# A change to a kernel

A Trainium2 kernel in raw Bass. Each change is traced through the code before it is run; then its result is given, and at the end why.

## The inputs

From the reference program:

~~~python
D_MODEL = 1024
BATCH = 1
SEQ = 1024
DEPTH = 1
DEC_BATCH = 8
DEC_SEQ = 4
PAST_LEN = 512
PAGE_SIZE = 128
HEAD_DIM = 64
A_HEADS = 8
A_WIDTH = A_HEADS * HEAD_DIM
CHUNK = 128
B_HEADS = 8
B_KV_HEADS = 4
B_WIDTH = B_HEADS * HEAD_DIM
KV_WIDTH = B_KV_HEADS * HEAD_DIM
MIX_WIDTH = A_WIDTH + B_WIDTH
IDX_HEADS = 4
IDX_DIM = 64
TOPK_MAX = 256
Q_BLOCK = 128
ROPE_THETA = 500000.0
ROT_DIM = HEAD_DIM // 4
ATTN_SCALE = HEAD_DIM ** -0.5
N_GROUPS = 4
EXPERTS_PER_GROUP = 8
N_EXPERTS = N_GROUPS * EXPERTS_PER_GROUP
TOP_K_EXPERTS = 2
D_EXPERT = 512
DEEPNORM_ALPHA = (2.0 * DEPTH) ** 0.25
DEEPNORM_BETA = (8.0 * DEPTH) ** -0.25
LN_EPS = 1e-5
S_AU = A_WIDTH
S_AV = S_AU + A_WIDTH
S_Q = S_AV + B_WIDTH
S_K = S_Q + KV_WIDTH
S_V = S_K + KV_WIDTH
S_QI = S_V + IDX_HEADS * IDX_DIM
S_KI = S_QI + IDX_DIM
IN_WIDTH = S_KI + IDX_HEADS
IN_SPLITS = (S_AU, S_AV, S_Q, S_K, S_V, S_QI, S_KI)
kernel_name = 'hymba_gmlp_dsa_hmoe_step'
~~~

The reference program's inputs, by name, type and shape:

~~~text
x_prompt: float32 [1, 1024, 1024]
x_sample: float32 [8, 4, 1024]
cache_k: float32 [1, 40, 128, 4, 64]
cache_v: float32 [1, 40, 128, 4, 64]
cache_kidx: float32 [1, 40, 128, 64]
page_table: int32 [8, 4]
c_prompt: float32 [1, 1024]
c_sample: float32 [8, 1024]
w_ada: float32 [1, 1024, 6144]
b_ada: float32 [1, 6144]
w_in: float32 [1, 1024, 2372]
a_ln_g: float32 [1, 8, 64]
a_ln_b: float32 [1, 8, 64]
w_spatial: float32 [1, 8, 128, 128]
b_spatial: float32 [1, 8, 128]
w_out: float32 [1, 1024, 1024]
ln1_g: float32 [1, 1024]
ln1_b: float32 [1, 1024]
w_group_router: float32 [1, 1024, 4]
w_expert_router: float32 [1, 1024, 4, 8]
w_gate: float32 [1, 32, 1024, 512]
w_up: float32 [1, 32, 1024, 512]
w_down: float32 [1, 32, 512, 1024]
ln2_g: float32 [1, 1024]
ln2_b: float32 [1, 1024]
~~~

## The kernel

This version passes the check below. Parts that the changes do not touch are left out, as marked.

~~~python
from contextlib import ExitStack
import numpy as np
import concourse.bass as bass
from concourse import mybir
F32 = mybir.dt.float32
I32 = mybir.dt.int32
U32 = mybir.dt.uint32
ALU = mybir.AluOpType
ACT = mybir.ActivationFunctionType
AX = mybir.AxisListType.X
P = 128
D = 1024
DC = D // P
SEQ = 1024
SEQS, DSEQ = 8, 4
NS = SEQS * DSEQ
TILES = SEQ // P
TOK = SEQ + NS
HD = 64
AH = 8
QH, KVH, IH = 8, 4, 4
PAST, PAGE = 512, 128
NPG = PAST // PAGE
# ... lines 24 to 27 left out
NE = NG * EPG
DE = 512
ALPHA = 2.0 ** 0.25
EPS = 1e-5
NEG_MASK = -1.0e30
NEG_INADM = -3.0e38
NEG_TAKEN = -3.4e38
MAXEXTRA = (2 * TOK) // P
SLOTS = NE + MAXEXTRA
# ... lines 37 to 40 left out
def rows(t):
    return P if t < TILES else NS
# ... lines 43 to 83 left out
    return at, np.concatenate(parts, axis=1)
def step_kernel(nc, a, outs):
# ... lines 86 to 98 left out
    mod_dram = nc.dram_tensor("mod_dram", (1 + SEQS, 6 * D), F32).ap()
    x1_dram = nc.dram_tensor("x1_dram", (TOK, D), F32).ap()
    h2_dram = nc.dram_tensor("h2_dram", (TOK, D), F32).ap()
    ys_dram = nc.dram_tensor("ys_dram", (SLOTS * P, D), F32).ap()
    with ExitStack() as keep, ExitStack() as tail:
        def sb(ctx, name, shape, dt=F32):
            return ctx.enter_context(nc.sbuf_tensor(name, shape, dt))
        def sem(ctx, name):
            return ctx.enter_context(nc.semaphore(name))
        psum = keep.enter_context(nc.psum_tensor("psum", [P, 8 * 512], F32))
        bank = [psum[:, 512 * i:512 * (i + 1)] for i in range(8)]
# ... lines 110 to 113 left out
        def c(name, r=P):
            n, w = at[name]
            return consts[0][0:r, n:n + w] if n < early else consts[1][0:r, n - early:n - early + w]
# ... lines 117 to 126 left out
        with ExitStack() as ctx:
# ... lines 128 to 251 left out
            with nc.Block() as block:
# ... lines 253 to 337 left out
                def _(pool):
                    g = nc.gpsimd
                    count = [0]
                    def then(ins):
                        count[0] += 1
                        ins.then_inc(poolc, 1)
                        pool.wait_ge(poolc, count[0])
# ... lines 345 to 367 left out
                    def head_sums(dst, x, r):
                        half = HD // 2
# ... lines 370 to 375 left out
                    def gate(t):
# ... lines 377 to 409 left out
                        then(g.tensor_tensor(var, var, c("minushalf", r)[:, 0:AH], ALU.pow))
# ... lines 411 to 506 left out
                def _(act):
# ... lines 508 to 530 left out
                    for kind, t, i in STEPS:
# ... lines 532 to 534 left out
                        elif kind == "group":
# ... lines 536 to 538 left out
                            src = bank[2 + n % 3][0:r, 0:w]
# ... lines 540 to 558 left out
                        elif kind == "post":
# ... lines 560 to 564 left out
                            dst = qiT[:, :, :] if t < TILES else qi_s[:, :, :]
# ... lines 566 to 589 left out
                def _(dve):
                    v = nc.vector
                    count = [0]
                    def then(ins):
                        count[0] += 1
                        ins.then_inc(dvec, 1)
                        dve.wait_ge(dvec, count[0])
# ... lines 597 to 606 left out
                    for kind, t, i in STEPS:
# ... lines 608 to 661 left out
                        elif kind == "ada":
# ... lines 663 to 665 left out
                                dve.wait_ge(s_modst2[n % 2], 16 * (n // 2 - 2))
                            half = slice(n % 2 * 512, (n % 2 + 1) * 512)
# ... lines 668 to 673 stand in the diff
            prob = sb(ctx, "prob", [P, 3, SEQ])
# ... lines 675 to 680 left out
            zero = sb(ctx, "zero", [P, D])
# ... lines 682 to 717 left out
            BTRN = {k: n for n, k in enumerate(BTR)}
# ... lines 719 to 724 stand in the diff
                                     zero[:, :]).then_inc(b_fill, 16)
                    sp.wait_ge(b_fill, 16 * MAXEXTRA)
                @block.gpsimd
                def _(pool):
                    g = nc.gpsimd
                    g.memset(zero[:, :], 0.0).then_inc(b_zero, 1)
                    g.memset(qz[:, :, :, :], 0.0).then_inc(b_z, 1)
                    pool.wait_ge(b_z, 1)
                    for t in range(TILES):
                        if t >= 2:
                            pool.wait_ge(b_trf, BTRN[("q", t - 2, 1)] + 1)
                        dst = qz[:, t % 2, :, :].rearrange("p (j b i) w -> p j b i w", j=2, b=2)
                        src = q_nat[:, t, :].rearrange("p (j b i w) -> p j b i w", j=2, b=2, i=2)
                        for b in range(2):
                            g.tensor_copy(dst[:, :, b, :, b * HD:(b + 1) * HD], src[:, :, b, :, :]).then_inc(b_qz, 1)
# ... lines 740 to 787 left out
                def _(act):
# ... lines 789 to 793 left out
                    for kind, m in ORDER:
# ... lines 795 to 801 left out
                        elif kind == "pT":
# ... lines 803 to 805 left out
                            s.activation(prob[:, m % 3, 0:keys], prob[:, m % 3, 0:keys], ACT.Exp, bias=nmx[:, m:m + 1],
                                         scale=HD ** -0.5, accum_out=den[:, m:m + 1]).then_inc(b_exp, 1)
# ... lines 808 to 814 left out
                def _(dve):
# ... lines 816 to 820 left out
                    for m in range(len(ITEMS) + 1):
                        if m < len(ITEMS):
# ... lines 823 to 828 left out
                            src = psum[:, 512 * (2 + 2 * (m % 2)):512 * (2 + 2 * (m % 2)) + keys]
                            v.tensor_tensor_reduce(out=prob[:, m % 3, 0:keys], in0=src, in1=(bias[:, bias_at[t]:bias_at[t] + keys] if t >= 2 else causal[:, t * P:t * P + keys]),
                                                   scale=1.0, scalar=NEG_TAKEN, op0=ALU.add, op1=ALU.max,
# ... lines 832 to 834 left out
                        if m >= 1:
# ... lines 836 to 843 left out
                            if h == QH - 1:
# ... lines 845 to 851 left out
                                v.tensor_tensor(o_nat[:, t % 2, :].rearrange("p (h d) -> p h d", h=QH),
                                                bank[6 + t % 2].rearrange("p (h d) -> p h d", h=QH),
# ... lines 854 to 863 stand in the diff
            isel = sb(ctx, "isel", [HD, SEQS, P])
# ... lines 865 to 871 left out
            pn = sb(ctx, "pn", [P, 2, NS])
# ... lines 873 to 880 stand in the diff
            c_tre = sem(ctx, "c_tre")
# ... lines 882 to 890 left out
            CTR = [("q", 0, 0)] + [(k, s, j) for s in range(SEQS) for k, j in (("ki", 0), ("k", 0), ("k", 1))]
# ... lines 892 to 906 stand in the diff
                    g.memset(qzs[:, :, :], 0.0).then_inc(c_qz, 1)
                    pool.wait_ge(c_qz, 1)
                    dst = qzs[:, :, :].rearrange("p (j b i) w -> p j b i w", j=2, b=2)
                    src = q_nat[0:NS, TILES, :].rearrange("p (j b i w) -> p j b i w", j=2, b=2, i=2)
                    for b in range(2):
                        g.tensor_copy(dst[:, :, b, :, b * HD:(b + 1) * HD], src[:, :, b, :, :]).then_inc(c_qz, 1)
                @block.tensor
                def _(pe):
# ... lines 915 to 924 left out
                    for i in range(3):
                        pe.wait_ge(c_pg[i], 16 * SEQS * NPG)
# ... lines 927 to 963 left out
                def _(act):
# ... lines 965 to 983 left out
                    for j in range(2):
                        act.wait_ge(c_o, j + 1)
                        for hh in range(4):
                            src, dst = HD * (hh // 2), HD * (hh % 2)
# ... lines 988 to 991 left out
                def _(dve):
                    v = nc.vector
                    count = [0]
                    def then(ins):
                        count[0] += 1
                        ins.then_inc(c_dve, 1)
                        dve.wait_ge(c_dve, count[0])
                    def cols(name, r):
                        return c(name, r).rearrange("p (s n) -> p s n", s=SEQS)
                    for h in range(IH):
                        v.tensor_tensor(isel[:, :, h * NS:(h + 1) * NS], qi_s[:, h:h + 1, :].to_broadcast([HD, SEQS, NS]),
                                        cols("seqcol", HD), ALU.mult).then_inc(c_sel, 1)
                        v.tensor_copy(wrow[h * NS:(h + 1) * NS, :], w_i[0:NS, TILES, h:h + 1]).then_inc(c_dve, 1)
# ... lines 1005 to 1012 left out
                    v.tensor_scalar(relw[:, PAST:L], bank[3][:, 0:DSEQ], 0.0, wrow[:, 0:1], ALU.max, ALU.mult).then_inc(c_w, 1)
# ... lines 1014 to 1023 left out
                    for j in range(2):
                        v.tensor_tensor(pr[:, j, 0:PAST], bank[4 + j], sc[:, 0:PAST], ALU.add)
                        then(v.tensor_tensor(pr[:, j, PAST:L], bank[6 + j][:, 0:DSEQ], sc[:, PAST:L], ALU.add))
                        then(v.tensor_reduce(st[:, j, 0:1], pr[:, j, :], AX, ALU.max))
                        v.tensor_scalar(st[:, j, 1:2], st[:, j, 0:1], -HD ** -0.5, None, ALU.mult).then_inc(c_nmx, 1)
                    for j in range(2):
                        dve.wait_ge(c_exp, j + 1)
                        then(v.reciprocal(st[:, j, 3:4], st[:, j, 2:3]))
                        then(v.tensor_scalar(pr[:, j, :], pr[:, j, :], st[:, j, 3:4], None, ALU.mult))
                        v.tensor_tensor(pn[:, j, :].rearrange("p (s n) -> p s n", s=SEQS),
# ... lines 1034 to 1039 stand in the diff
            z = sb(ctx, "z", [P, 2, D])
            h2 = sb(ctx, "h2", [P, 2, D])
            h2T = sb(ctx, "h2T", [P, DC, P])
            vec = {n: sb(ctx, n, [P, D]) for n in ("gate1", "shift2", "scale2", "ln1_g", "ln1_b")}
            rw = sb(ctx, "rw", [P, DC, NG + NE])
            stat = sb(ctx, "stat", [P, 2, 2, 6])
            mv = sb(ctx, "mv", [P, 2, 2])
# ... lines 1047 to 1064 left out
            with nc.Block() as block:
# ... lines 1066 to 1125 left out
                def _(act):
                    for t in range(TA):
                        r = rows(t)
                        for j in range(2):
                            act.wait_ge(d_trf, 2 * t + j + 1)
                            if t >= 1:
                                act.wait_ge(d_lg, t)
                            nc.scalar.activation(h2T[:, 4 * j:4 * j + 4, 0:r], bank[j].rearrange("p (k r) -> p k r", k=4)[:, :, 0:r],
                                                 ACT.Copy).then_inc(d_tre, 1)
                        act.wait_ge(d_lg, t + 1)
                        nc.scalar.activation(logit[0:r, t, :], bank[6][0:r, 0:NG + NE], ACT.Copy).then_inc(d_lge, 1)
# ... lines 1137 to 1144 left out
                        g.tensor_tensor(mv[0:r, b, 1:2], mv[0:r, b, 1:2], c("minushalf", r)[:, 0:1], ALU.pow).then_inc(d_rs, 1)
# ... lines 1146 to 1155 left out
                def _(dve):
                    v = nc.vector
                    count = [0]
                    def then(ins):
                        count[0] += 1
                        ins.then_inc(d_dve, 1)
                        dve.wait_ge(d_dve, count[0])
                    v.memset(logit[:, TILES, :], 0.0).then_inc(d_dve, 1)
                    count[0] += 1
                    for t in range(TA):
# ... lines 1166 to 1178 left out
                        v.bn_aggr(mv[0:r, b, :], stat[0:r, b, :, :]).then_inc(d_mv, 1)
                        dve.wait_ge(d_rs, t + 1)
                        then(v.tensor_scalar(zz, zz, mv[0:r, b, 0:1], mv[0:r, b, 1:2], ALU.subtract, ALU.mult))
                        then(v.tensor_tensor(zz, zz, vec["ln1_g"][0:r, :], ALU.mult))
                        v.tensor_tensor(zz, zz, vec["ln1_b"][0:r, :], ALU.add).then_inc(d_x1, 1)
        tail.close()
        consts.append(sb(keep, "const_r", [P, table.shape[1] - early]))
        vec2 = {n: sb(keep, "v2" + n, [P, D]) for n in ("gate2", "ln2_g", "ln2_b")}
        g_v = sem(keep, "g_v")
        weight = sb(keep, "weight", [P, 2, TILES + 1])
# ... lines 1189 to 1194 stand in the diff
            gmax, gsum, gw = sb(ctx, "gmax", R), sb(ctx, "gsum", R), sb(ctx, "gw", R)
            gs, ohg, gpri = t3("gs", NG), t3("ohg", NG), t3("gpri", NG)
# ... lines 1197 to 1208 left out
            extra = sb(ctx, "extra", [P, NE])
# ... lines 1210 to 1228 left out
            DV = {}
            with nc.Block() as block:
# ... lines 1231 to 1236 stand in the diff
                    count = [0]
                    dve.wait_ge(e_const, 16)
                    def then(ins):
                        count[0] += 1
                        ins.then_inc(e_dve, 1)
                        dve.wait_ge(e_dve, count[0])
                    def bc(x, *shape):
                        return x.to_broadcast(list(shape))
# ... lines 1245 to 1318 left out
                def _(act):
                    act.wait_ge(e_dve, DV["gs"])
                    nc.scalar.activation(gs[:, :, :], gs[:, :, :], ACT.Exp).then_inc(e_exp, 1)
                    act.wait_ge(e_dve, DV["ex"])
                    nc.scalar.activation(ex[:, :], ex[:, :], ACT.Exp).then_inc(e_exp, 1)
                @block.tensor
                def _(pe):
                    pe.wait_ge(e_m, 1)
                    m = msum[:, :, :].rearrange("p t e -> p (t e)")
                    nc.tensor.matmul(bank[2][:, 0:TA * NE], c("before"), m, start=True, stop=True).then_inc(e_pre, 1)
                    nc.tensor.matmul(bank[3][:, 0:TA * NE], c("ones"), m, start=True, stop=True).then_inc(e_pre, 1)
                    for n in range(2 * TA):
                        pe.wait_ge(e_one, 2 * n + 2)
# ... lines 1332 to 1352 stand in the diff
            f_xv = sem(ctx, "f_xv")
            f_g = sem(ctx, "f_g")
            f_u = sem(ctx, "f_u")
            f_silu = sem(ctx, "f_silu")
            f_hid = sem(ctx, "f_hid")
            f_th = sem(ctx, "f_th")
            f_ht = sem(ctx, "f_ht")
            f_d = sem(ctx, "f_d")
# ... lines 1361 to 1366 stand in the diff
                step(2, 0, 1)
                with eng.Fori(1, (NE - 2) // 2) as i:
                    step(2 * i + 1, 1, i)
                    step(2 * i + 2, 0, i + 1)
# ... lines 1371 to 1377 stand in the diff
            def up_mm(b):
                for k in range(DC):
                    last = nc.tensor.matmul(bank[3], xgT[:, b, k, :], wu[:, b, k, :], start=(k == 0), stop=(k == DC - 1))
                return last
            def down_mm(b):
                for half in range(2):
                    for k in range(KD):
                        last = nc.tensor.matmul(bank[4 + half], hidT[:, b, k, :], wd[:, b, k, half * 512:(half + 1) * 512],
                                                start=(k == 0), stop=(k == KD - 1))
                return last
            def x_transposes(b):
                x = xg[:, b, :].rearrange("p (m k) -> p k m", k=DC)
                for k in range(DC):
                    last = nc.tensor.transpose(bank[1 if k < 4 else 7][:, (k % 4) * P:(k % 4 + 1) * P], x[:, k, :], c("ident"))
                return last
            def hid_transposes(b):
                h = hid[:, b, :].rearrange("p (m k) -> p k m", k=KD)
                for k in range(KD):
                    last = nc.tensor.transpose(bank[0][:, k * P:(k + 1) * P], h[:, k, :], c("ident"))
                return last
# ... lines 1398 to 1409 stand in the diff
                            for n, w, used in (("g", wg, f_g), ("u", wu, f_u), ("d", wd, f_d)):
# ... lines 1411 to 1416 stand in the diff
                        if e >= 2:
# ... lines 1418 to 1423 stand in the diff
                    x_transposes(0).then_inc(f_tx, 1)
                    def step(e, b, half):
                        pe.wait_ge(f_xa, e + 1)
                        pe.wait_ge(f_xv, e + 1)
                        pe.wait_ge(f_w["g"][b], 16 * (half + 1))
                        if at_least(e, 1):
                            pe.wait_ge(f_silu, e)
                        gate_mm(b).then_inc(f_g, 1)
                        if at_least(e, 1):
                            pe.wait_ge(f_hid, e)
                            hid_transposes(1 - b).then_inc(f_th, 1)
                        pe.wait_ge(f_w["u"][b], 16 * (half + 1))
                        up_mm(b).then_inc(f_u, 1)
                        if not (type(e) is int and e == NE - 1):
                            pe.wait_ge(f_x[1 - b], 16 * (half + 1 + b))
                            x_transposes(1 - b).then_inc(f_tx, 1)
                        if at_least(e, 1):
                            down(e, 1 - b, half + (b - 1))
                    def down(e, b, half):
                        pe.wait_ge(f_ht, e)
                        pe.wait_ge(f_w["d"][b], 16 * (half + 1))
                        if type(e) is not int or e >= 2:
                            pe.wait_ge(f_ya, e - 1)
                            pe.wait_ge(f_yv, e - 1)
                        down_mm(b).then_inc(f_d, 1)
                    steps(pe, step)
# ... lines 1450 to 1455 stand in the diff
                    def x_part(e, b):
                        act.wait_ge(f_tx, e + 1)
                        s.activation(xgT[:, b, 0:4, :], bank[1], ACT.Copy).then_inc(f_xa, 1)
                    def hid_part(e, b):
                        act.wait_ge(f_th, e)
                        s.activation(hidT[:, b, :, :], bank[0], ACT.Copy).then_inc(f_ht, 1)
                    def y_part(e, b, half):
                        act.wait_ge(f_d, e)
                        if type(e) is not int or e >= 3:
                            act.wait_ge(f_st[b], 16 * half)
                        s.activation(yy[:, b, 0:512], bank[4], ACT.Copy).then_inc(f_ya, 1)
                        act.wait_ge(f_ya, e)
                        act.wait_ge(f_yv, e)
                        dst = ys_v[e - 1] if type(e) is int else ys_v[bass.ds(e - 1, 1), :, :].rearrange("e p n -> p (e n)")
                        act.dma_start(dst, yy[:, b, :]).then_inc(f_st[b], 16)
                    x_part(0, 0)
                    def step(e, b, half):
                        act.wait_ge(f_g, e + 1)
                        s.activation(silu[:, b, :], bank[2], ACT.Silu).then_inc(f_silu, 1)
                        if at_least(e, 1):
                            hid_part(e, 1 - b)
                        if not (type(e) is int and e == NE - 1):
                            x_part(e + 1, 1 - b)
                        if at_least(e, 1):
                            y_part(e, 1 - b, half + b - 1)
                    steps(act, step)
                    hid_part(NE, 1)
# ... lines 1483 to 1488 stand in the diff
                    def x_part(e, b):
                        dve.wait_ge(f_tx, e + 1)
                        v.tensor_copy(xgT[:, b, 4:8, :], bank[7]).then_inc(f_xv, 1)
                    def y_part(e, b, half):
                        dve.wait_ge(f_d, e)
                        if type(e) is not int or e >= 3:
                            dve.wait_ge(f_st[b], 16 * half)
                        v.tensor_copy(yy[:, b, 512:1024], bank[5]).then_inc(f_yv, 1)
                    x_part(0, 0)
                    def step(e, b, half):
                        dve.wait_ge(f_silu, e + 1)
                        dve.wait_ge(f_u, e + 1)
                        v.tensor_tensor(hid[:, b, :], silu[:, b, :], bank[3], ALU.mult).then_inc(f_hid, 1)
                        if not (type(e) is int and e == NE - 1):
                            x_part(e + 1, 1 - b)
                        if at_least(e, 1):
# ... lines 1505 to 1651 stand in the diff
                    count = [0]
                    def then(ins):
# ... lines 1654 to 1679 stand in the diff
_OUTS = [(1, SEQ, D), (SEQS, DSEQ, D), (1, 1, SEQ, KVH, HD), (1, 1, SEQ, KVH, HD), (1, 1, SEQ, HD),
         (1, SEQS, DSEQ, KVH, HD), (1, SEQS, DSEQ, KVH, HD), (1, SEQS, DSEQ, HD), (1, SEQS, DSEQ, AH, HD)]
# ... lines 1682 to 1695 left out
~~~

## The check

Each version is built for the chip and then run in the instruction-level simulator with its race detector on. The run must end, and the outputs must be finite and agree with the reference within bounds. A version can fail by a data race, a semaphore race, a deadlock, NaN or inf, wrong values, a read of memory that it has not written, or a refusal by the build. The simulator fills memory that was never written with NaN and refuses most reads of bytes that still belong to an earlier tile. The race detector takes semaphore waits and drains, with what follows from them, as order. Queue order serves between TensorE's matmuls and transposes, except in the row-tile case below; on another engine it does not order a compute instruction's write after an earlier compute instruction's read, whatever the distance. It also counts as data races, when nothing orders them, two engines on one PSUM bank and 32-partition quadrant, reads included; two matmuls from different row tiles of one tiling mode into one bank and quadrant; and two Pool instructions in which different Q7 cores both read or both write the same 16 partitions, the cores being counted from each operand's start partition. A wait on an engine's compute instruction covers its earlier compute instructions. Most reads of SBUF or PSUM bytes last written under another tensor's name are refused, padding included.

## Change 1, to the kernel above

~~~diff
--- before.py
+++ after.py
@@ -668,6 +668,13 @@
                             v.scalar_tensor_tensor(out=x_nat[0:1 + SEQS, 0, half], in0=bank[2 + n % 2][0:1 + SEQS, :],
                                                    scalar=1.0 if CH[n] in (2, 3, 8, 9) else 0.0, in1=x_nat[0:1 + SEQS, 1, half],
                                                    op0=ALU.add, op1=ALU.add).then_inc(s_modn2, 1)
+        pages = tail.enter_context(ExitStack())
+        pt = sb(pages, "pt", [1, SEQS * NPG], I32)
+        ki_pg = sb(pages, "ki_pg", [P, SEQS * NPG, HD])
+        k_pg = sb(pages, "k_pg", [P, SEQS * NPG, KVH * HD])
+        v_pg = sb(pages, "v_pg", [P, SEQS * NPG, KVH * HD])
+        c_pt = sem(pages, "c_pt")
+        c_pg = [sem(pages, f"c_pg{i}") for i in range(3)]
         with ExitStack() as ctx:
             qz = sb(ctx, "qz", [P, 2, QH, P])
             qzT = sb(ctx, "qzT", [P, 2, QH, P])
@@ -719,6 +726,13 @@
             with nc.Block() as block:
                 @block.sync
                 def _(sp):
+                    sp.dma_start(pt[:, :], a["page_table"].rearrange("b n -> (b n)").unsqueeze(0)).then_inc(c_pt, 16)
+                    sp.wait_ge(c_pt, 16)
+                    with sp.Fori(0, SEQS * NPG) as i:
+                        page = sp.value_load(pt[0:1, bass.ds(i, 1)], min_val=0, max_val=a["cache_k"].shape[1] - 1)
+                        sp.dma_start(ki_pg[:, bass.ds(i, 1), :], a["cache_kidx"][0, bass.ds(page, 1), :, :].rearrange("n p d -> p n d")).then_inc(c_pg[0], 16)
+                        sp.dma_start(k_pg[:, bass.ds(i, 1), :], a["cache_k"][0, bass.ds(page, 1), :, :, :].rearrange("n p h d -> p n (h d)")).then_inc(c_pg[1], 16)
+                        sp.dma_start(v_pg[:, bass.ds(i, 1), :], a["cache_v"][0, bass.ds(page, 1), :, :, :].rearrange("n p h d -> p n (h d)")).then_inc(c_pg[2], 16)
                     sp.wait_ge(b_zero, 1)
                     with sp.Fori(NE, SLOTS) as i:
                         sp.dma_start(ys_dram.rearrange("(e p) n -> e p n", p=P)[bass.ds(i, 1), :, :].rearrange("e p n -> p (e n)"),
@@ -854,10 +868,6 @@
                                                 rden[:, e].unsqueeze(2).to_broadcast([P, QH, HD]), ALU.mult).then_inc(b_o, 1)
         L = PAST + DSEQ
         with ExitStack() as ctx:
-            pt = sb(ctx, "pt", [1, SEQS * NPG], I32)
-            ki_pg = sb(ctx, "ki_pg", [P, SEQS * NPG, HD])
-            k_pg = sb(ctx, "k_pg", [P, SEQS * NPG, KVH * HD])
-            v_pg = sb(ctx, "v_pg", [P, SEQS * NPG, KVH * HD])
             qzs = sb(ctx, "qzs", [NS, QH, P])
             qzsT = sb(ctx, "qzsT", [P, QH, NS])
             qsel = sb(ctx, "qsel", [P, 2, SEQS, P])
@@ -873,8 +883,6 @@
             prT = sb(ctx, "prT", [P, 2, NPG, P])
             pnT = sb(ctx, "pnT", [NS, 2, P])
             st = sb(ctx, "st", [P, 2, 4])
-            c_pt = sem(ctx, "c_pt")
-            c_pg = [sem(ctx, f"c_pg{i}") for i in range(3)]
             c_qz = sem(ctx, "c_qz")
             c_sel = sem(ctx, "c_sel")
             c_trf = sem(ctx, "c_trf")
@@ -892,15 +900,6 @@
             CTR += [x for j in range(2) for x in (("p", j, 0), ("pn", j, 0))]
             CTRN = {k: n for n, k in enumerate(CTR)}
             with nc.Block() as block:
-                @block.sync
-                def _(sp):
-                    sp.dma_start(pt[:, :], a["page_table"].rearrange("b n -> (b n)").unsqueeze(0)).then_inc(c_pt, 16)
-                    sp.wait_ge(c_pt, 16)
-                    with sp.Fori(0, SEQS * NPG) as i:
-                        page = sp.value_load(pt[0:1, bass.ds(i, 1)], min_val=0, max_val=a["cache_k"].shape[1] - 1)
-                        sp.dma_start(ki_pg[:, bass.ds(i, 1), :], a["cache_kidx"][0, bass.ds(page, 1), :, :].rearrange("n p d -> p n d")).then_inc(c_pg[0], 16)
-                        sp.dma_start(k_pg[:, bass.ds(i, 1), :], a["cache_k"][0, bass.ds(page, 1), :, :, :].rearrange("n p h d -> p n (h d)")).then_inc(c_pg[1], 16)
-                        sp.dma_start(v_pg[:, bass.ds(i, 1), :], a["cache_v"][0, bass.ds(page, 1), :, :, :].rearrange("n p h d -> p n (h d)")).then_inc(c_pg[2], 16)
                 @block.gpsimd
                 def _(pool):
                     g = nc.gpsimd
@@ -1034,6 +1033,7 @@
                                         pr[:, j:j + 1, PAST:L].to_broadcast([P, SEQS, DSEQ]),
                                         c("own").unsqueeze(2).to_broadcast([P, SEQS, DSEQ]), ALU.mult).then_inc(c_pn, 1)
         TA = TILES + 1
+        pages.close()
         with ExitStack() as ctx:
             w_o = sb(ctx, "w_o", [P, DC, D])
             xr = sb(ctx, "xr", [P, 2, D])
@@ -1189,6 +1189,17 @@
         slot = sb(keep, "slot", [P, 2, TILES + 1], I32)
         tokens = sb(keep, "tokens", [P, SLOTS], I32)
         exi = sb(keep, "exi", [1, MAXEXTRA + 1], I32)
+        x1 = sb(keep, "x1", [P, 4, D])
+        g_x = [sem(keep, f"g_x{i}") for i in range(4)]
+        weights = keep.enter_context(ExitStack())
+        wg = sb(weights, "wg", [P, 2, DC, DE])
+        wu = sb(weights, "wu", [P, 2, DC, DE])
+        wd = sb(weights, "wd", [P, 2, DE // P, D])
+        KD = DE // P
+        wg_v = a["w_gate"][0].rearrange("e (p k) f -> e p k f", k=DC)
+        wu_v = a["w_up"][0].rearrange("e (p k) f -> e p k f", k=DC)
+        wd_v = a["w_down"][0].rearrange("e (p k) n -> e p k n", k=KD)
+        f_w = {n: [sem(keep, f"f_w{n}{i}") for i in range(2)] for n in "gud"}
         with ExitStack() as ctx:
             R = [P, TA]
             t3 = lambda n, k: sb(ctx, n, [P, TA, k])
@@ -1231,6 +1242,9 @@
                 @block.sync
                 def _(sp):
                     sp.dma_start(consts[1][:, :], a["table"][:, early:table.shape[1]]).then_inc(e_const, 16)
+                    for e in range(2):
+                        for w, view, n in ((wg, wg_v, "g"), (wu, wu_v, "u"), (wd, wd_v, "d")):
+                            sp.dma_start(w[:, e, :, :], view[e]).then_inc(f_w[n][e], 16)
                 @block.vector
                 def _(dve):
                     v = nc.vector
@@ -1332,21 +1346,13 @@
                         last = nc.tensor.matmul(bank[4][:, 0:SLOTS], onepos[:, n, :], onetile[:, n, :], start=(n == 0), stop=(n == 2 * TA - 1))
                     last.then_inc(e_list, 1)
         with ExitStack() as ctx:
-            wg = sb(ctx, "wg", [P, 2, DC, DE])
-            wu = sb(ctx, "wu", [P, 2, DC, DE])
-            wd = sb(ctx, "wd", [P, 2, DE // P, D])
             xg = sb(ctx, "xg", [P, 2, D])
             xgT = sb(ctx, "xgT", [P, 2, DC, P])
             silu = sb(ctx, "silu", [P, 2, DE])
             hid = sb(ctx, "hid", [P, 2, DE])
             hidT = sb(ctx, "hidT", [P, 2, DE // P, P])
             yy = sb(ctx, "yy", [P, 2, D])
-            KD = DE // P
-            wg_v = a["w_gate"][0].rearrange("e (p k) f -> e p k f", k=DC)
-            wu_v = a["w_up"][0].rearrange("e (p k) f -> e p k f", k=DC)
-            wd_v = a["w_down"][0].rearrange("e (p k) n -> e p k n", k=KD)
             ys_v = ys_dram.rearrange("(e p) n -> e p n", p=P)
-            f_w = {n: [sem(ctx, f"f_w{n}{i}") for i in range(2)] for n in "gud"}
             f_x = [sem(ctx, f"f_x{i}") for i in range(2)]
             f_tx = sem(ctx, "f_tx")
             f_xa = sem(ctx, "f_xa")
@@ -1361,6 +1367,7 @@
             f_ya = sem(ctx, "f_ya")
             f_yv = sem(ctx, "f_yv")
             f_st = [sem(ctx, f"f_st{i}") for i in range(2)]
+            x_st = sem(ctx, "x_st")
             def steps(eng, step):
                 step(0, 0, 0)
                 step(1, 1, 0)
@@ -1371,7 +1378,17 @@
                 step(NE - 1, 1, (NE - 2) // 2)
             def at_least(e, n):
                 return e >= n if type(e) is int else n <= 1
-            def gate_mm(b, base_sem=None):
+            def extras(eng, body):
+                n = eng.value_load(exi[0:1, MAXEXTRA:MAXEXTRA + 1], min_val=0, max_val=MAXEXTRA)
+                for b in range(2):
+                    with eng.If(n > b):
+                        body(NE + b, b, NE // 2)
+                with eng.Fori(1, MAXEXTRA // 2) as i:
+                    for b in range(2):
+                        with eng.If(n > 2 * i + b):
+                            body(2 * i + NE + b, b, i + NE // 2)
+                return n
+            def gate_mm(b):
                 for k in range(DC):
                     last = nc.tensor.matmul(bank[2], xgT[:, b, k, :], wg[:, b, k, :], start=(k == 0), stop=(k == DC - 1))
                 return last
@@ -1398,12 +1415,9 @@
             with nc.Block() as block:
                 @block.sync
                 def _(sp):
-                    def load(e, b):
-                        return [(wg[:, b, :, :], wg_v[e], f_w["g"][b]), (wu[:, b, :, :], wu_v[e], f_w["u"][b]),
-                                (wd[:, b, :, :], wd_v[e], f_w["d"][b])]
-                    for e in range(2):
-                        for dst, src, s in load(e, e):
-                            sp.dma_start(dst, src).then_inc(s, 16)
+                    sp.dma_start(vec2["gate2"][:, :], mod_dram[0, 5 * D:6 * D].partition_broadcast(P)).then_inc(x_st, 16)
+                    for n in ("ln2_g", "ln2_b"):
+                        sp.dma_start(vec2[n][:, :], a[n][0].partition_broadcast(P)).then_inc(g_v, 16)
                     with sp.Fori(0, (NE - 2) // 2) as i:
                         for b in range(2):
                             e = 2 * i + b
@@ -1411,6 +1425,15 @@
                                 src = {"g": wg_v, "u": wu_v, "d": wd_v}[n][bass.ds(e + 2, 1), :, :, :].rearrange("e p k n -> p (e k) n")
                                 sp.wait_ge(used, e + 1)
                                 sp.dma_start(w[:, b, :, :], src).then_inc(f_w[n][b], 16)
+                    def extra(e, b, half):
+                        owner = sp.value_load(exi[0:1, bass.ds(e - NE, 1)], min_val=0, max_val=NE - 1)
+                        for n, w, view, used in (("g", wg, wg_v, f_g), ("u", wu, wu_v, f_u), ("d", wd, wd_v, f_d)):
+                            sp.wait_ge(used, e - 1)
+                            sp.dma_start(w[:, b, :, :], view[bass.ds(owner, 1), :, :, :].rearrange("e p k n -> p (e k) n")).then_inc(f_w[n][b], 16)
+                    n = extras(sp, extra)
+                    sp.wait_ge(x_st, 16 * (n + 1))
+                    for t in range(4):
+                        sp.dma_start(x1[:, t, :], x1_dram[t * P:(t + 1) * P, :]).then_inc(g_x[t], 16)
                 @block.gpsimd
                 def _(pool):
                     for e in range(NE):
@@ -1418,6 +1441,12 @@
                             pool.wait_ge(f_tx, e - 1)
                         nc.gpsimd.indirect_dma_start(out=xg[:, e % 2, :], out_offset=None, in_=h2_dram[:, :],
                                                      in_offset=bass.IndirectOffsetOnAxis(ap=tokens[:, e:e + 1].bitcast(U32), axis=0)).then_inc(f_x[e % 2], 16)
+                    n = pool.value_load(exi[0:1, MAXEXTRA:MAXEXTRA + 1], min_val=0, max_val=MAXEXTRA)
+                    for i in range(MAXEXTRA):
+                        with pool.If(n > i):
+                            pool.wait_ge(f_tx, NE + i - 1)
+                            nc.gpsimd.indirect_dma_start(out=xg[:, i % 2, :], out_offset=None, in_=h2_dram[:, :],
+                                                         in_offset=bass.IndirectOffsetOnAxis(ap=tokens[:, NE + i:NE + i + 1].bitcast(U32), axis=0)).then_inc(f_x[i % 2], 16)
                 @block.tensor
                 def _(pe):
                     pe.wait_ge(f_x[0], 16)
@@ -1450,6 +1479,23 @@
                     pe.wait_ge(f_hid, NE)
                     hid_transposes(1).then_inc(f_th, 1)
                     down(NE, 1, NE // 2 - 1)
+                    def extra(e, b, half):
+                        pe.wait_ge(f_x[b], 16 * (half + 1))
+                        x_transposes(b).then_inc(f_tx, 1)
+                        pe.wait_ge(f_xa, e + 1)
+                        pe.wait_ge(f_xv, e + 1)
+                        pe.wait_ge(f_w["g"][b], 16 * (half + 1))
+                        gate_mm(b).then_inc(f_g, 1)
+                        pe.wait_ge(f_w["u"][b], 16 * (half + 1))
+                        up_mm(b).then_inc(f_u, 1)
+                        pe.wait_ge(f_hid, e + 1)
+                        hid_transposes(b).then_inc(f_th, 1)
+                        pe.wait_ge(f_ht, e + 1)
+                        pe.wait_ge(f_w["d"][b], 16 * (half + 1))
+                        pe.wait_ge(f_ya, e)
+                        pe.wait_ge(f_yv, e)
+                        down_mm(b).then_inc(f_d, 1)
+                    extras(pe, extra)
                 @block.scalar
                 def _(act):
                     s = nc.scalar
@@ -1483,6 +1529,19 @@
                     y_part(NE, 1, NE // 2 - 1)
                     for b in range(2):
                         act.wait_ge(f_st[b], 16 * NE // 2)
+                    def extra(e, b, half):
+                        x_part(e, b)
+                        act.wait_ge(f_g, e + 1)
+                        s.activation(silu[:, b, :], bank[2], ACT.Silu).then_inc(f_silu, 1)
+                        hid_part(e + 1, b)
+                        act.wait_ge(x_st, 16 * (e - NE + 1))
+                        act.wait_ge(f_d, e + 1)
+                        s.activation(yy[:, b, 0:512], bank[4], ACT.Copy).then_inc(f_ya, 1)
+                        act.wait_ge(f_ya, e + 1)
+                        act.wait_ge(f_yv, e + 1)
+                        dst = ys_v[e] if type(e) is int else ys_v[bass.ds(e, 1), :, :].rearrange("e p n -> p (e n)")
+                        act.dma_start(dst, yy[:, b, :]).then_inc(x_st, 16)
+                    extras(act, extra)
                 @block.vector
                 def _(dve):
                     v = nc.vector
@@ -1505,147 +1564,100 @@
                             y_part(e, 1 - b, half + b - 1)
                     steps(dve, step)
                     y_part(NE, 1, NE // 2 - 1)
-            x_w = sem(ctx, "x_w")
-            x_x = sem(ctx, "x_x")
-            x_tx = sem(ctx, "x_tx")
-            x_xe = sem(ctx, "x_xe")
-            x_gu = sem(ctx, "x_gu")
-            x_silu = sem(ctx, "x_silu")
-            x_hid = sem(ctx, "x_hid")
-            x_th = sem(ctx, "x_th")
-            x_ht = sem(ctx, "x_ht")
-            x_d = sem(ctx, "x_d")
-            x_y = sem(ctx, "x_y")
-            x_st = sem(ctx, "x_st")
-            def extras(eng, body):
-                n = eng.value_load(exi[0:1, MAXEXTRA:MAXEXTRA + 1], min_val=0, max_val=MAXEXTRA)
-                with eng.Fori(0, MAXEXTRA) as i:
-                    with eng.If(n > i):
-                        body(i)
-                return n
-            with nc.Block() as block:
-                @block.sync
-                def _(sp):
-                    def body(i):
-                        e = sp.value_load(exi[0:1, bass.ds(i, 1)], min_val=0, max_val=NE - 1)
-                        for w, view in ((wg, wg_v), (wu, wu_v), (wd, wd_v)):
-                            sp.dma_start(w[:, 0, :, :], view[bass.ds(e, 1), :, :, :].rearrange("e p k n -> p (e k) n")).then_inc(x_w, 16)
-                        sp.wait_ge(x_y, 2 * (i + 1))
-                        sp.dma_start(ys_v[bass.ds(i + NE, 1), :, :].rearrange("e p n -> p (e n)"), yy[:, 0, :]).then_inc(x_st, 16)
-                    sp.dma_start(vec2["gate2"][:, :], mod_dram[0, 5 * D:6 * D].partition_broadcast(P)).then_inc(x_st, 16)
-                    n = extras(sp, body)
-                    sp.wait_ge(x_st, 16 * (n + 1))
-                    for n in ("ln2_g", "ln2_b"):
-                        sp.dma_start(vec2[n][:, :], a[n][0].partition_broadcast(P)).then_inc(g_v, 16)
-                @block.gpsimd
-                def _(pool):
-                    n = pool.value_load(exi[0:1, MAXEXTRA:MAXEXTRA + 1], min_val=0, max_val=MAXEXTRA)
-                    for i in range(MAXEXTRA):
-                        with pool.If(n > i):
-                            if i >= 1:
-                                pool.wait_ge(x_tx, i)
-                            nc.gpsimd.indirect_dma_start(out=xg[:, 0, :], out_offset=None, in_=h2_dram[:, :],
-                                                         in_offset=bass.IndirectOffsetOnAxis(ap=tokens[:, NE + i:NE + i + 1].bitcast(U32), axis=0)).then_inc(x_x, 16)
-                @block.tensor
-                def _(pe):
-                    def body(i):
-                        pe.wait_ge(x_x, 16 * (i + 1))
-                        x_transposes(0).then_inc(x_tx, 1)
-                        pe.wait_ge(x_xe, 2 * (i + 1))
-                        pe.wait_ge(x_w, 48 * (i + 1))
-                        gate_mm(0)
-                        up_mm(0).then_inc(x_gu, 1)
-                        pe.wait_ge(x_hid, i + 1)
-                        hid_transposes(0).then_inc(x_th, 1)
-                        pe.wait_ge(x_ht, i + 1)
-                        down_mm(0).then_inc(x_d, 1)
-                    extras(pe, body)
-                @block.scalar
-                def _(act):
-                    def body(i):
-                        act.wait_ge(x_tx, i + 1)
-                        nc.scalar.activation(xgT[:, 0, 0:4, :], bank[1], ACT.Copy).then_inc(x_xe, 1)
-                        act.wait_ge(x_gu, i + 1)
-                        nc.scalar.activation(silu[:, 0, :], bank[2], ACT.Silu).then_inc(x_silu, 1)
-                        act.wait_ge(x_th, i + 1)
-                        nc.scalar.activation(hidT[:, 0, :, :], bank[0], ACT.Copy).then_inc(x_ht, 1)
-                        act.wait_ge(x_st, 16 * (i + 1))
-                        act.wait_ge(x_d, i + 1)
-                        nc.scalar.activation(yy[:, 0, 0:512], bank[4], ACT.Copy).then_inc(x_y, 1)
-                    extras(act, body)
-                @block.vector
-                def _(dve):
-                    def body(i):
-                        dve.wait_ge(x_tx, i + 1)
-                        nc.vector.tensor_copy(xgT[:, 0, 4:8, :], bank[7]).then_inc(x_xe, 1)
-                        dve.wait_ge(x_silu, i + 1)
-                        nc.vector.tensor_tensor(hid[:, 0, :], silu[:, 0, :], bank[3], ALU.mult).then_inc(x_hid, 1)
-                        dve.wait_ge(x_st, 16 * (i + 1))
-                        dve.wait_ge(x_d, i + 1)
-                        nc.vector.tensor_copy(yy[:, 0, 512:1024], bank[5]).then_inc(x_y, 1)
-                    extras(dve, body)
+                    def extra(e, b, half):
+                        x_part(e, b)
+                        dve.wait_ge(f_silu, e + 1)
+                        dve.wait_ge(f_u, e + 1)
+                        v.tensor_tensor(hid[:, b, :], silu[:, b, :], bank[3], ALU.mult).then_inc(f_hid, 1)
+                        if type(e) is int:
+                            dve.wait_ge(f_st[b], 16 * NE // 2)
+                        else:
+                            dve.wait_ge(x_st, 16 * (e - NE))
+                        dve.wait_ge(f_d, e + 1)
+                        v.tensor_copy(yy[:, b, 512:1024], bank[5]).then_inc(f_yv, 1)
+                    extras(dve, extra)
+        weights.close()
         with ExitStack() as ctx:
-            y1 = sb(ctx, "y1", [P, 3, D])
-            y2 = sb(ctx, "y2", [P, 3, D])
-            x1 = sb(ctx, "x1", [P, 3, D])
+            y1 = sb(ctx, "y1", [P, 4, D])
+            y2 = sb(ctx, "y2", [P, 4, D])
+            gate2_s = sb(ctx, "gate2_s", [NS, D])
             stat = sb(ctx, "stat2", [P, 2, 6])
             mv = sb(ctx, "mv2", [P, 2, 2])
             y_tile = [outs[0][0, t * P:(t + 1) * P, :] for t in range(TILES)] + [outs[1].rearrange("b t d -> (b t) d")]
             g_gv = sem(ctx, "g_gv")
-            g_y = [sem(ctx, f"g_y{i}") for i in range(3)]
-            g_x = [sem(ctx, f"g_x{i}") for i in range(3)]
+            g_y = [sem(ctx, f"g_y{i}") for i in range(4)]
             g_dve = sem(ctx, "g_dve")
             g_w1 = sem(ctx, "g_w1")
+            g_both = sem(ctx, "g_both")
             g_gated = sem(ctx, "g_gated")
+            g_sum = sem(ctx, "g_sum")
             g_mv = sem(ctx, "g_mv")
-            g_pool = sem(ctx, "g_pool")
+            g_ctr = sem(ctx, "g_ctr")
+            g_eps = sem(ctx, "g_eps")
             g_rs = sem(ctx, "g_rs")
+            g_norm = sem(ctx, "g_norm")
             g_out = sem(ctx, "g_out")
-            g_st = [sem(ctx, f"g_st{i}") for i in range(3)]
+            g_st = [sem(ctx, f"g_st{i}") for i in range(4)]
             with nc.Block() as block:
                 @block.sync
                 def _(sp):
-                    for t in range(3):
-                        sp.dma_start(x1[:, t, :], x1_dram[t * P:(t + 1) * P, :]).then_inc(g_x[t], 16)
+                    for i in range(SEQS):
+                        sp.dma_start(gate2_s[i * DSEQ:(i + 1) * DSEQ, :],
+                                     mod_dram[1 + i, 5 * D:6 * D].partition_broadcast(DSEQ)).then_inc(g_gv, 16)
                     for t in range(TA):
                         r = rows(t)
+                        sp.wait_ge(g_x[t % 4], 16 * (t // 4 + 1))
                         sp.wait_ge(g_out, t + 1)
-                        sp.dma_start(y_tile[t], x1[0:r, t % 3, :]).then_inc(g_st[t % 3], 16)
-                        if t == TILES - 1:
-                            sp.wait_ge(g_gated, TILES)
-                            for i in range(SEQS):
-                                sp.dma_start(vec2["gate2"][i * DSEQ:(i + 1) * DSEQ, :],
-                                             mod_dram[1 + i, 5 * D:6 * D].partition_broadcast(DSEQ)).then_inc(g_gv, 16)
-                        if t + 3 < TA:
-                            sp.wait_ge(g_st[t % 3], 16 * (t // 3 + 1))
-                            r3 = rows(t + 3)
-                            sp.dma_start(x1[0:r3, t % 3, :], x1_dram[(t + 3) * P:(t + 3) * P + r3, :]).then_inc(g_x[t % 3], 16)
-                    for i in range(3):
-                        sp.wait_ge(g_st[i], 16 * 3)
+                        sp.dma_start(y_tile[t], x1[0:r, t % 4, :]).then_inc(g_st[t % 4], 16)
+                        if t + 4 < TA:
+                            sp.wait_ge(g_st[t % 4], 16 * (t // 4 + 1))
+                            r4 = rows(t + 4)
+                            sp.dma_start(x1[0:r4, t % 4, :], x1_dram[(t + 4) * P:(t + 4) * P + r4, :]).then_inc(g_x[t % 4], 16)
+                    for i in range(4):
+                        sp.wait_ge(g_st[i], 16 * len(range(i, TA, 4)))
                 @block.gpsimd
                 def _(pool):
                     g = nc.gpsimd
                     def gather(t):
                         r = rows(t)
                         for k, y in enumerate((y1, y2)):
-                            g.indirect_dma_start(out=y[0:r, t % 3, :], out_offset=None, in_=ys_dram[:, :],
-                                                 in_offset=bass.IndirectOffsetOnAxis(ap=slot[0:r, k, t:t + 1].bitcast(U32), axis=0)).then_inc(g_y[t % 3], 16)
+                            g.indirect_dma_start(out=y[0:r, t % 4, :], out_offset=None, in_=ys_dram[:, :],
+                                                 in_offset=bass.IndirectOffsetOnAxis(ap=slot[0:r, k, t:t + 1].bitcast(U32), axis=0)).then_inc(g_y[t % 4], 16)
                     for t in range(3):
                         gather(t)
-                    for t in range(TA):
-                        r, b = rows(t), t % 2
-                        pool.wait_ge(g_mv, t + 1)
-                        g.tensor_scalar(mv[0:r, b, 1:2], mv[0:r, b, 1:2], EPS, None, ALU.add).then_inc(g_pool, 1)
-                        pool.wait_ge(g_pool, t + 1)
-                        g.tensor_tensor(mv[0:r, b, 1:2], mv[0:r, b, 1:2], c("minushalf", r)[:, 0:1], ALU.pow).then_inc(g_rs, 1)
+                    for t in range(TA + 2):
+                        if t < TA:
+                            r, f = rows(t), y1[0:rows(t), t % 4, :]
+                            pool.wait_ge(g_both, t + 1)
+                            if t == TILES:
+                                pool.wait_ge(g_gv, 16 * SEQS)
+                            gate = vec2["gate2"] if t < TILES else gate2_s
+                            g.tensor_tensor(f, f, gate[0:r, :], ALU.mult).then_inc(g_gated, 1)
+                        if 1 <= t <= TA:
+                            r, b = rows(t - 1), (t - 1) % 2
+                            pool.wait_ge(g_mv, t)
+                            g.tensor_scalar(mv[0:r, b, 1:2], mv[0:r, b, 1:2], EPS, None, ALU.add).then_inc(g_eps, 1)
+                            pool.wait_ge(g_eps, t)
+                            g.tensor_tensor(mv[0:r, b, 1:2], mv[0:r, b, 1:2], c("minushalf", r)[:, 0:1], ALU.pow).then_inc(g_rs, 1)
                         if t + 3 < TA:
                             gather(t + 3)
+                        if t >= 2:
+                            r = rows(t - 2)
+                            x = x1[0:r, (t - 2) % 4, :]
+                            pool.wait_ge(g_norm, t - 1)
+                            g.tensor_tensor(x, x, vec2["ln2_b"][0:r, :], ALU.add).then_inc(g_out, 1)
                 @block.scalar
                 def _(act):
-                    for t in range(TA):
-                        r, b = rows(t), t % 3
-                        act.wait_ge(g_y[b], 32 * (t // 3 + 1))
-                        nc.scalar.activation(y1[0:r, b, :], y1[0:r, b, :], ACT.Copy, scale=weight[0:r, 0, t:t + 1]).then_inc(g_w1, 1)
+                    for t in range(TA + 2):
+                        if t < TA:
+                            r, b = rows(t), t % 4
+                            act.wait_ge(g_y[b], 32 * (t // 4 + 1))
+                            nc.scalar.activation(y1[0:r, b, :], y1[0:r, b, :], ACT.Copy, scale=weight[0:r, 0, t:t + 1]).then_inc(g_w1, 1)
+                        if t >= 2:
+                            r, x = rows(t - 2), x1[0:rows(t - 2), (t - 2) % 4, :]
+                            act.wait_ge(g_ctr, t - 1)
+                            act.wait_ge(g_rs, t - 1)
+                            nc.scalar.activation(x, x, ACT.Copy, scale=mv[0:r, t % 2, 1:2]).then_inc(g_norm, 1)
                 @block.vector
                 def _(dve):
                     v = nc.vector
@@ -1654,26 +1666,27 @@
                         count[0] += 1
                         ins.then_inc(g_dve, 1)
                         dve.wait_ge(g_dve, count[0])
-                    dve.wait_ge(g_v, 32)
-                    for t in range(TA):
-                        r, b = rows(t), t % 3
-                        f, x, m = y1[0:r, b, :], x1[0:r, b, :], mv[0:r, t % 2, :]
-                        dve.wait_ge(g_w1, t + 1)
-                        dve.wait_ge(g_y[b], 32 * (t // 3 + 1))
-                        then(v.scalar_tensor_tensor(out=f, in0=y2[0:r, b, :], scalar=weight[0:r, 1, t:t + 1], in1=f, op0=ALU.mult, op1=ALU.add))
-                        if t == TILES:
-                            dve.wait_ge(g_gv, 16 * SEQS)
-                        v.tensor_tensor(f, f, vec2["gate2"][0:r, :], ALU.mult).then_inc(g_gated, 1)
-                        dve.wait_ge(g_gated, t + 1)
-                        dve.wait_ge(g_x[b], 16 * (t // 3 + 1))
-                        then(v.scalar_tensor_tensor(out=x, in0=x, scalar=ALPHA, in1=f, op0=ALU.mult, op1=ALU.add))
-                        v.bn_stats(stat[0:r, 0, :], x[:, 0:512])
-                        then(v.bn_stats(stat[0:r, 1, :], x[:, 512:1024]))
-                        v.bn_aggr(m, stat[0:r, :, :]).then_inc(g_mv, 1)
-                        dve.wait_ge(g_rs, t + 1)
-                        then(v.tensor_scalar(x, x, m[:, 0:1], m[:, 1:2], ALU.subtract, ALU.mult))
-                        then(v.tensor_tensor(x, x, vec2["ln2_g"][0:r, :], ALU.mult))
-                        v.tensor_tensor(x, x, vec2["ln2_b"][0:r, :], ALU.add).then_inc(g_out, 1)
+                    for t in range(TA + 1):
+                        if t < TA:
+                            r, b = rows(t), t % 4
+                            dve.wait_ge(g_w1, t + 1)
+                            dve.wait_ge(g_y[b], 32 * (t // 4 + 1))
+                            v.scalar_tensor_tensor(out=y1[0:r, b, :], in0=y2[0:r, b, :], scalar=weight[0:r, 1, t:t + 1],
+                                                   in1=y1[0:r, b, :], op0=ALU.mult, op1=ALU.add).then_inc(g_both, 1)
+                        if t >= 1:
+                            r, b = rows(t - 1), (t - 1) % 4
+                            f, x, m = y1[0:r, b, :], x1[0:r, b, :], mv[0:r, (t - 1) % 2, :]
+                            dve.wait_ge(g_gated, t)
+                            dve.wait_ge(g_x[b], 16 * ((t - 1) // 4 + 1))
+                            then(v.scalar_tensor_tensor(out=x, in0=x, scalar=ALPHA, in1=f, op0=ALU.mult, op1=ALU.add))
+                            v.bn_stats(stat[0:r, 0, :], x[:, 0:512])
+                            then(v.bn_stats(stat[0:r, 1, :], x[:, 512:1024]))
+                            if t >= 3:
+                                dve.wait_ge(g_norm, t - 2)
+                            v.bn_aggr(m, stat[0:r, :, :]).then_inc(g_mv, 1)
+                            dve.wait_ge(g_mv, t)
+                            v.scalar_tensor_tensor(out=x, in0=x, scalar=m[:, 0:1], in1=vec2["ln2_g"][0:r, :],
+                                                   op0=ALU.subtract, op1=ALU.mult).then_inc(g_ctr, 1)
 _INS = ['x_prompt', 'x_sample', 'cache_k', 'cache_v', 'cache_kidx', 'page_table', 'c_prompt', 'c_sample',
         'w_ada', 'b_ada', 'w_in', 'a_ln_g', 'a_ln_b', 'w_spatial', 'b_spatial', 'w_out', 'ln1_g', 'ln1_b',
         'w_group_router', 'w_expert_router', 'w_gate', 'w_up', 'w_down', 'ln2_g', 'ln2_b']
~~~

### Trace

1. Hunks in order.
- 668: `pt`, `ki_pg`, `k_pg`, `v_pg`, `c_pt`, `c_pg` move to a stack `pages`, opened before the prompt-attention phase.
- 719: the page loads move to that phase's `sp` queue; 854, 873, 892 remove the old copies; 1034 closes `pages`.
- 1189: `x1` (4 slots), `g_x` and `f_w` go to `keep`; `wg`, `wu`, `wd` to `weights`.
- 1231: weight loads for experts 0 and 1 move to the routing block.
- 1332 to 1371: old allocations removed; `x_st` and a two-buffer `extras` added.
- 1398: the `gate2` load (on `x_st`) and the `ln2_g`, `ln2_b` loads (on `g_v`) move to the start of the expert block.
- 1411 to 1505: extra slots run inside the expert block on `f_*` semaphores; `x1` preload; the `x_*` block is removed.
- Final phase: 4 slots, `gate2_s`, work split over Pool, ACT, DVE; `dve.wait_ge(g_v, 32)` removed.

2. Pages. Are the early loads covered? The consumer keeps `pe.wait_ge(c_pg[i], 16 * SEQS * NPG)` = 512, which 32 trips of 16 reach only when all have landed. The pages add 32·64·4 + 2·32·256·4 = 73,728 bytes plus 128 for `pt` to the prompt phase. That phase's other tensors are left out, so no total can be formed.

3. Expert-phase space. Weights 3 × 32,768 = 98,304; `xg`, `xgT`, `yy` 24,576; `silu`, `hid`, `hidT` 12,288; `vec2` 12,288; new `x1` 16,384. Sum 163,840 plus constants and earlier `keep` tensors, whose sizes are left out. Usable is about 208 KiB. The routing phase now also holds 114,688 bytes of weights and `x1` beside unprinted tensors.

4. Early weights. `f_w[n][e]` gets 16 for e = 0, 1 in the routing block and lives in `keep`. PE step 0 waits `f_w["g"][0] >= 16`, as before. Per buffer: 1 + 15 loop trips = 256 after the main experts.

5. Extras, constants: TOK = 1056, MAXEXTRA = 2112 // 128 = 16, NE = 32. Static e = 32, 33 with half = 16; loop i = 1..7 gives e = 34..47, half = 17..23.
- `sp`, e = 32: waits `f_g >= 31`, meaning expert 30 (b = 0) is done with `wg[:, 0]`; likewise `f_u` and `f_d` ≥ 31. The load brings `f_w` to 272 = 16·17, PE's wait. e = 33 waits 32 (expert 31, b = 1). e = 47 waits 46 (slot 45, b = 1); PE waits 16·24 = 384 = 256 + 8·16.
- Is the `f_d >= 31` wait a cycle? `down(31, …)` depends only on main loads, so it is met.
- Pool, i = 0: `f_tx >= 31`, expert 30's transposes have read `xg[:, 0]`; `f_x[0]` becomes 272, PE's wait.

6. PSUM in the extras. Does `x_transposes` for e = 32 overwrite banks 1 and 7 under a reader? PE waited `f_xa`, `f_xv` ≥ 32 at step 31. Bank 2: PE waited `f_hid >= 32`, and DVE's increment follows `f_silu >= 32`; the same wait frees bank 3. Bank 0: `down(NE)` waited `f_ht >= 32`. Banks 4 and 5: `f_ya`, `f_yv` ≥ e. For e = 33 the previous extra's waits `f_xa >= 33`, `f_hid >= 33`, `f_ht >= 33` serve. SBUF: `xgT[:, b]` and `hidT[:, b]` writes follow `f_tx`, `f_th` increments that come after PE's earlier matmul readers. `silu[:, b]` follows `f_g >= e+1`, after PE's `f_hid` wait.

7. `yy` and `x_st`. ACT e = 32 waits `x_st >= 16` (gate2 load) after both `f_st` ≥ 256. Each store is issued only after `x_st >= 16·(e−NE+1)`, so increments are serial: e = 34 waits 48, both earlier stores landed. DVE e = 34 waits 32: gate2 plus store 32, the last reader of `yy[:, 0]`; store 33 cannot be issued before 32 is reached. `sp` finally waits 16·(n+1), covering `gate2` and all `ys_dram` extra stores.

8. Final phase, `y1`/`y2`. `gather(t+3)` writes slot (t−1)%4. At t = 1, `gather(4)` rewrites slot 0: Pool has waited `g_mv >= 1`, raised by `bn_aggr` of tile 0, later on DVE than the reads of `y1[0]`, `y2[0]`; DVE had waited `g_gated >= 1` and `g_w1`. At t = 5, `gather(8)` follows `g_mv >= 5`, tile 4. `g_y[0]` rounds: 32, 64, 96, each issued after the previous round was consumed.

9. `x1` and `mv`. Preload gives `g_x[t]` 16; DVE waits 16·((t−1)//4+1). Chain per tile: DVE centre (`g_ctr`), ACT scale (`g_ctr`, `g_rs`, then `g_norm`), Pool add (`g_out`), store, `g_st` wait, reload. ACT uses `mv[t % 2]` for tile t−2, same parity. `bn_aggr` at t = 3 rewrites `mv[0]` after `g_norm >= 1`, tile 0's ACT read. DVE reads column 0 while Pool writes column 1: disjoint bytes. `stat` rewrite follows `g_mv >= t`. Final `g_st` counts 48, 32, 32, 32 match tiles {0,4,8}, {1,5}, {2,6}, {3,7}. Arithmetic ((x−μ)·g)·rstd + b equals the old form. Pool operands start at partition 0; consecutive Pool instructions sharing bytes (`mv` add, pow) have `g_eps` between them.

10. Deadlock test. Pool t: needs `g_both >= t+1` (DVE iteration t, first part), `g_mv >= t` (same iteration, needs `g_gated >= t` from Pool t−1 and `g_norm >= t−2` from ACT iteration t−1). ACT t needs `g_rs >= t−1` from Pool t−1. DVE t = 5 needs the reload of tile 4, after `g_out >= 1` from Pool t = 2. No cycle.

11. `ln2_g`, `ln2_b`. Writers: `sp.dma_start(vec2[n][:, :], …).then_inc(g_v, 16)`, two DMAs. Readers: DVE's `in1=vec2["ln2_g"][0:r, :]` at t = 1 and Pool's add of `vec2["ln2_b"]` at t = 2. The old DVE code began with `dve.wait_ge(g_v, 32)`; the hunk removes it, and the new Pool, ACT, DVE and `sp` bodies of the final block are printed without any wait on `g_v`. Does another wait cover them? `x_st` counts `gate2` and stores only. `g_x`, `f_w` waits concern later DMAs from the same queue; the Trainium skill, "DMA: Bandwidth & Descriptors", states that HWDGE completion is not FIFO per issuing engine and that only a DMA's own full semaphore count means its data landed. Whether a block's end waits for DMAs in flight, the Trainium skill does not say; the kernel's explicit waits at block ends (`b_fill`, `f_st`, `x_st`) and the old `g_v` wait across that same boundary point against it. The data will have landed long before in time, so values stay right, but write and read are unordered.

12. Weighing. The extras, slot rotation and counts close. Space in the prompt and routing phases cannot be summed and would, if exceeded, be refused first. On the printed lines, the fault is step 11: no wait orders the `ln2_g` DMA before DVE's read in `scalar_tensor_tensor` at tile 0, on every schedule. The forecast is a data race on `vec2["ln2_g"]`, then `vec2["ln2_b"]`.

Verdict before the run: it fails with a data race (chance of passing: 17 in 100).

### Result

The version passed the check.

## Why change 1 passed

A near version deadlocked:

~~~text
DeadlockException: Deadlock detected!
simulate(): machine quiescent with 14 timeline(s) still parked — deadlock:
  Core 0: PL waits for SP, SP waits for PL.
  The program has branches, so an instruction said to be still to come may never run.
  Core 0: PL is stuck at I-8947 (TensorTensor, kernel.py:1635): g_gv (Sem231) is 0 and must be >= 128. SP I-8815 (DMACopy, kernel.py:1611) would add 16, but comes 1 instruction after I-8813, where SP is stuck; 7 more instructions would add to it.
  Core 0: SP is stuck at I-8813 (DMACopy, kernel.py:1607)
~~~

From that version to this one:

~~~diff
--- before.py
+++ after.py
@@ -1581,4 +1581,5 @@
             y1 = sb(ctx, "y1", [P, 4, D])
             y2 = sb(ctx, "y2", [P, 4, D])
+            gate2_s = sb(ctx, "gate2_s", [NS, D])
             stat = sb(ctx, "stat2", [P, 2, 6])
             mv = sb(ctx, "mv2", [P, 2, 2])
@@ -1601,4 +1602,7 @@
                 @block.sync
                 def _(sp):
+                    for i in range(SEQS):
+                        sp.dma_start(gate2_s[i * DSEQ:(i + 1) * DSEQ, :],
+                                     mod_dram[1 + i, 5 * D:6 * D].partition_broadcast(DSEQ)).then_inc(g_gv, 16)
                     for t in range(TA):
                         r = rows(t)
@@ -1606,9 +1610,4 @@
                         sp.wait_ge(g_out, t + 1)
                         sp.dma_start(y_tile[t], x1[0:r, t % 4, :]).then_inc(g_st[t % 4], 16)
-                        if t == TILES - 2:
-                            sp.wait_ge(g_gated, TILES)
-                            for i in range(SEQS):
-                                sp.dma_start(vec2["gate2"][i * DSEQ:(i + 1) * DSEQ, :],
-                                             mod_dram[1 + i, 5 * D:6 * D].partition_broadcast(DSEQ)).then_inc(g_gv, 16)
                         if t + 4 < TA:
                             sp.wait_ge(g_st[t % 4], 16 * (t // 4 + 1))
@@ -1633,5 +1632,6 @@
                             if t == TILES:
                                 pool.wait_ge(g_gv, 16 * SEQS)
-                            g.tensor_tensor(f, f, vec2["gate2"][0:r, :], ALU.mult).then_inc(g_gated, 1)
+                            gate = vec2["gate2"] if t < TILES else gate2_s
+                            g.tensor_tensor(f, f, gate[0:r, :], ALU.mult).then_inc(g_gated, 1)
                         if 1 <= t <= TA:
                             r, b = rows(t - 1), (t - 1) % 2
~~~

The tightest place is Pool's `pool.wait_ge(g_gv, 16 * SEQS)` at t = 8. Pool adds `ln2_b` two tiles late, so it raises `g_out` for tile 6 (count 7) in iteration 8, behind that wait.

In the near version SP issued the eight `g_gv` loads under `if t == TILES - 2`, after the store of tile 6, which needs `g_out >= 7`. That fits the message: PL is stuck at I-8947 with `g_gv` 0 of 128, and I-8815 comes after I-8813, where SP is stuck. By the diff's numbering, line 1607 is that store, line 1611 is the `g_gv` load and line 1635 is Pool's gate multiply. The kernel before change 1 was safe because DVE raised `g_out` for tile 7 before it waited on `g_gv`.

The rule comes from the code: an increment must not be issued behind a wait that its own waiter releases only behind its wait for that increment. Here `gate2_s` is a separate buffer, loaded at the top of SP's queue with no wait before it.

The unwaited `g_v` loads remain in this version and raised no race. They are likely covered by DVE's wait on `g_x[0] >= 16`, a later SP DMA. Pool's `ln2_b` read follows through `g_ctr` and `g_norm`. The result does not name the edge used; the block boundary and PE's waits on the later `f_w` loads from SP are the other candidates. The chip was not run.

The trace in hindsight. Step 11 went wrong: "`g_x`, `f_w` waits concern later DMAs from the same queue", dismissed because completion "is not FIFO per issuing engine".

It shortened the page. The Trainium skill, "DMA: Bandwidth & Descriptors", says a semaphore increment lands only after every earlier write from that SDMA engine, and its counter-example is a later DMA on one engine. The preload `x1[:, t, :]` spans 128 partitions, so 16 engines, and SP issues it after the `ln2_g` and `ln2_b` loads. `dve.wait_ge(g_x[b], 16 * ((t - 1) // 4 + 1))` precedes the first `ln2_g` read. Step 12's "on every schedule" therefore does not follow.

Step 10 said "No cycle" without visiting `g_gv` or `gate2_s`, the edge on which the near version hung. The counts in steps 2 to 9 recount correctly.

To carry over. When a DMA's own wait is removed, check whether the reader waits, directly or through a chain, on the full count of a later 128-partition DMA from the same queue before forecasting a race. When work is skewed by tiles across engines, check for each late load that its issuing queue does not first wait on a count raised behind the load's consumer.
